# A change to a kernel

A Trainium2 kernel in Tile for eight cores. Each change is traced through the code before it is run; then its result is given, and at the end why.

## The inputs

From the reference program:

~~~python
D_MODEL = 1024
BATCH = 1
SEQ = 256
DEPTH = 2
CHUNK = 64
N_A = DEPTH // 2
N_B = DEPTH - N_A
D_FF = 2816
GMLP_WIDTH = 4 * D_MODEL
GMLP_HALF = GMLP_WIDTH // 2
GMLP_WINDOW = 128
GMLP_GROUPS = 8
GMLP_GROUP_DIM = GMLP_HALF // GMLP_GROUPS
N_HEADS = 16
HEAD_DIM = D_MODEL // N_HEADS
LEFT_CHUNKS = 8
BAND = (LEFT_CHUNKS + 1) * CHUNK
LEFT_PAD = LEFT_CHUNKS * CHUNK
MAX_REL = 4 * CHUNK
N_REL = (CHUNK - 1) + MAX_REL + 1
ALPHA = (2.0 * DEPTH) ** 0.25
BETA = (8.0 * DEPTH) ** -0.25
LN_EPS = 1e-5
N_MOD = 9
kernel_name = "hybrid_gmlp_yoco_chunk_attention_encoder"
_drawn_inputs = setup_float32
def setup_float32(seed: int = 0) -> dict:
    key = jax.random.key(0)
    ks = jax.random.split(key, 24)
    D = D_MODEL
    f32 = jnp.float32
    nrm = lambda k, shape: jax.random.normal(k, shape, dtype=f32)
    v_scale = jnp.concatenate([jnp.ones((D,), f32), jnp.full((D,), BETA, f32)])
    return {
        "x": nrm(ks[0], (BATCH, SEQ, D)),
        "c": nrm(ks[1], (BATCH, D)),
        "w_ada": nrm(ks[2], (DEPTH, D, N_MOD * D)) * (0.1 * D ** -0.5),
        "b_ada": nrm(ks[3], (DEPTH, N_MOD * D)) * 0.01,
        "ln_g": 1.0 + 0.01 * nrm(ks[4], (DEPTH, 3, D)),
        "ln_b": 0.01 * nrm(ks[5], (DEPTH, 3, D)),
        "ffn_gu": nrm(ks[6], (DEPTH, 2, D, 2 * D_FF)) * D ** -0.5,
        "ffn_down": nrm(ks[7], (DEPTH, 2, D_FF, D)) * (BETA * D_FF ** -0.5),
        "gmlp_w_in": nrm(ks[8], (N_A, D, GMLP_WIDTH)) * D ** -0.5,
        "gmlp_b_in": 0.01 * nrm(ks[9], (N_A, GMLP_WIDTH)),
        "gmlp_ln_g": 1.0 + 0.01 * nrm(ks[10], (N_A, GMLP_HALF)),
        "gmlp_ln_b": 0.01 * nrm(ks[11], (N_A, GMLP_HALF)),
        "gmlp_w_s": nrm(ks[12], (N_A, GMLP_GROUPS, GMLP_WINDOW, GMLP_WINDOW)) * (0.5 * GMLP_WINDOW ** -0.5),
        "gmlp_b_s": 1.0 + 0.01 * nrm(ks[13], (N_A, GMLP_GROUPS, GMLP_WINDOW)),
        "gmlp_w_out": nrm(ks[14], (N_A, GMLP_HALF, D)) * (BETA * GMLP_HALF ** -0.5),
        "w_ada_kv": nrm(ks[15], (D, 2 * D)) * (0.1 * D ** -0.5),
        "b_ada_kv": 0.01 * nrm(ks[16], (2 * D,)),
        "w_kv": nrm(ks[17], (D, 2 * D)) * D ** -0.5 * v_scale[None, :],
        "attn_w_q": nrm(ks[18], (N_B, D, D)) * D ** -0.5,
        "attn_rel_bias": 0.5 * nrm(ks[19], (N_B, N_HEADS, N_REL)),
        "attn_w_o": nrm(ks[20], (N_B, D, D)) * (BETA * D ** -0.5),
    }
def setup_float32(seed=0):
    import zlib
    import numpy as np
    out = dict(_drawn_inputs(seed))
    spreads = {}
    factors = {'b_ada': 8.0,
     'gmlp_b_in': 8.0,
     'gmlp_ln_g': 64.0,
     'gmlp_ln_b': 64.0,
     'gmlp_b_s': 54.774,
     'w_ada_kv': 5.077,
     'b_ada_kv': 27.216,
     'attn_rel_bias': 4.599}
    for name, (base, spread) in spreads.items():
        noise = np.random.default_rng([zlib.crc32(name.encode()), seed]).standard_normal(out[name].shape)
        drawn = base * np.exp(spread * noise) if base else spread * noise
        out[name] = __import__('jax').numpy.asarray(drawn.astype(out[name].dtype))
    for name, factor in factors.items():
        out[name] = (out[name] * factor).astype(out[name].dtype)
    return out
def setup_inputs():
    return {k: jnp.asarray(v).astype(jnp.bfloat16) for k, v in setup_float32(0).items()}
~~~

## The kernel

This version passes the check below. Parts that the changes do not touch are left out, as marked.

~~~python
import concourse.bass as bass
from concourse import mybir
F32 = mybir.dt.float32
BF16 = mybir.dt.bfloat16
ALU = mybir.AluOpType
ACT = mybir.ActivationFunctionType
AX = mybir.AxisListType
C8 = ("core_a", "core_b", "hbm")
ALPHA = (2.0 * 2) ** 0.25
EPS = 1e-5
FC = (128, 128, 96)
FF = 352
OUTSTANDING = 3
WARM = (0, 0, 0)
def input_shard_spec():
    return {
        "ffn_down": (None, None, C8, None),
        "gmlp_ln_g": (None, C8),
        "gmlp_ln_b": (None, C8),
        "gmlp_w_s": (None, C8, None, None),
        "gmlp_b_s": (None, C8, None),
        "gmlp_w_out": (None, C8, None),
        "attn_w_q": (None, None, C8),
        "attn_rel_bias": (None, C8, None),
        "attn_w_o": (None, C8, None),
    }
def kernel(tc, ins, outs):
    nc = tc.nc
    out = outs[0]
    G = [list(range(8))]
    with tc.sbuf_pool(name="sb", bufs=1) as sb, tc.sbuf_pool(name="wk", bufs=2) as wk, tc.psum_pool(
        name="pa", bufs=4
    ) as pa, tc.psum_pool(name="pb", bufs=3) as pb, tc.psum_pool(name="pw", bufs=1) as pw:
        cnt = [0]
        def T(shape, dt, name="t"):
            cnt[0] += 1
            return sb.tile(shape, dt, name=f"{name}_{cnt[0]}")
        def R(shape, dt, slot):
            return sb.tile(shape, dt, name="slot_" + slot)
        def K(shape, dt, name):
            return wk.tile(shape, dt, name="k_" + name)
        def P():
            return pa.tile([128, 512], F32, name="mm")
        def PS():
            return pb.tile([128, 512], F32, name="st")
        queue = []
        def dma(out, in_):
            i = nc.sync.dma_start(out=out, in_=in_)
            if len(queue) >= OUTSTANDING:
                tc.add_manual_dep(
                    i.ins,
                    queue[-OUTSTANDING].ins.name,
                    mybir.DependencyInfo(mybir.DependencyClass.Sync, mybir.DependencyReason.DATA),
                    reason="pace",
                )
            queue.append(i)
            if later:
                o, a = later.pop(0)
                nc.sync.dma_start(out=o, in_=a)
            return i
        later = []
        def small(out, in_):
            later.append((out, in_))
        def rows(dst, r, ap, n):
            small(dst[r : r + n, :], ap.rearrange("(q p) -> q p", p=128))
# ... lines 66 to 89 left out
        def load_gu(l, i):
            wg = R([128, 8, 2, FF], BF16, "ada2" if l + i == 2 else f"gu{l}{i}")
            src = ins["ffn_gu"][l, i].rearrange("(k p) n -> p k n", p=128)
            for k in range(0, 8, 4):
                for t in range(2):
                    dma(wg[:, k : k + 4, t, :], src[:, k : k + 4, bass.ds(pid * FF + t * 2816, FF)])
            return wg
        def load_dn(l, i):
            wd = R([128, 3, 1024], BF16, "ada1" if l + i == 2 else f"dn{l}{i}")
            dsrc = ins["ffn_down"][l, i]
            for c in range(3):
                dma(wd[0 : FC[c], c, :], dsrc[c * 128 : c * 128 + FC[c]])
            return wd
        WG, WD = {}, {}
        WG[0, 0] = load_gu(0, 0)
        ada1 = R([128, 8, 7, 128], BF16, "ada1")
        v = ada1[:].rearrange("p k q n -> p k (q n)")
        for k in range(0, 8, 4):
            dma(v[:, k : k + 4, 0:384], w_ada[0][:, k : k + 4, bass.ds(pid * 384 + 2048, 384)])
        WD[0, 0] = load_dn(0, 0)
        w_in = T([128, 8, 2, 256], BF16, "win")
        src = ins["gmlp_w_in"][0].rearrange("(k p) n -> p k n", p=128)
        for k in range(0, 8, 4):
            for t in range(2):
                dma(w_in[:, k : k + 4, t, :], src[:, k : k + 4, bass.ds(pid * 256 + t * 2048, 256)])
        binv = T([128, 256], BF16, "binv")
        small(binv[:], ins["gmlp_b_in"][0][bass.ds(pid * 256 + 2048, 256)].unsqueeze(0).broadcast_to([128, 256]))
        ws = T([128, 128], BF16, "ws")
        small(ws[:], ins["gmlp_w_s"][0, 0])
# ... lines 119 to 126 left out
        w_out = T([128, 2, 1024], BF16, "wout")
# ... lines 128 to 130 left out
        WD[0, 1] = load_dn(0, 1)
# ... lines 132 to 136 left out
        WD[1, 0] = load_dn(1, 0)
# ... lines 138 to 155 left out
        w_o = R([128, 1, 1024], BF16, "ada0")
# ... lines 157 to 164 left out
        ident = T([128, 128], BF16, "ident")
# ... lines 166 to 183 left out
        nc.vector.memset(eps2[:, 1:2], 0.0)
        def table(func):
            nc.scalar.activation(dummy[:], nhalf[:], func)
        plan = {}
        def X(name, shape, dt):
            plan[name] = T(shape, dt, "rx")
# ... lines 190 to 194 left out
        for h in range(2):
            X(("zk", h), [128, 8, 128], BF16)
            X(("vst", h), [128, 8, 2], F32)
            for n in range(6):
                if n < 2:
                    X(("y", n, h), [128, 8, 131], BF16)
                    X(("z", n, h), [128, 8, 128], BF16)
                else:
                    plan["y", n, h] = plan["y", n - 2, h]
                    plan["z", n, h] = plan["z", n - 2, h]
                X(("q", n, h), [128, 8, 2], F32)
        names = list(plan)
        ET = mybir.EngineType
        order = tc.manual_schedule(engines={ET.PE, ET.Activation, ET.DVE})
        with tc.collective(replica_groups=G, shared_outs=[plan[n][:] for n in names], sems=len(names)) as cc, order:
            sem = dict(zip(names, cc.sems))
            def bcast(name, src):
                dst = plan[name]
                cc.remote_dma_broadcast_einops(dst[:], src, remote_sem=sem[name], repeat="R p f -> S p R f")
                cc.wait_inc(sem[name], 16, acquire=[dst[:]])
                return dst
            def a2a(name, src):
                dst = plan[name]
                cc.remote_dma_broadcast_einops(dst[:], src, remote_sem=sem[name], rearrange="R P S F -> S P R F")
                cc.wait_inc(sem[name], 16, acquire=[dst[:]])
                return dst
            pr = pb.tile([128, 128], BF16, name="st")
            nc.tensor.transpose(pr[:, 0:10], ra[0:10, :], ident[0:10, 0:10])
            ca = T([128, 8], BF16, "ca")
            nc.scalar.activation(ca[:], pr[:, 0:8], ACT.Silu)
            b0 = T([128, 2], F32, "b0")
            nc.vector.tensor_copy(b0[:], pr[:, 8:10])
            sx = T([128, 2], F32, "sx")
            junk = T([128, 1024], BF16, "junk")
            for h in range(2):
                nc.scalar.activation(junk[:], xt[:, h, :], ACT.Copy, scale=ALPHA / 8, accum_out=sx[:, h : h + 1])
            scratch = pw.tile([128, 512], F32, name="scratch")
            wsrc = T([128, 512], BF16, "wsrc")
            nc.vector.memset(wsrc[:], 0.0)
            def warm(n):
                for _ in range(n):
                    nc.tensor.matmul(scratch[:], lhsT=ident[:], rhs=wsrc[:], start=True, stop=True)
            def modmm(ps, o0, w, nq, q0=0):
                for q in range(nq):
                    for k in range(8):
                        nc.tensor.matmul(ps[:, o0 + q : o0 + q + 1], lhsT=w[:, k, (q0 + q) * 128 : (q0 + q + 1) * 128], rhs=ca[:, k : k + 1],
                                         start=k == 0, stop=k == 7)
            psx = []
            def transpose_x(h):
                ps = [pa.tile([128, 4, 128], BF16, name="mm") for _ in range(2)]
                for k in range(8):
                    nc.tensor.transpose(ps[k // 4][:, k % 4, :], xt[:, h, k * 128 : (k + 1) * 128], ident[:])
                psx.append(ps)
            xo = T([128, 2, 128], BF16, "xo")
            transpose_x(0)
            transpose_x(1)
            ps = PS()
            modmm(ps, 0, ada0, 2)
            m0 = T([128, 2], F32, "m0")
            nc.vector.tensor_tensor(m0[:], ps[:, 0:2], b0[:], ALU.add)
# ... lines 255 to 263 left out
            def modulate(h):
                for k in range(4):
                    nc.vector.tensor_scalar(h0[h][:, k, :], psx[h][0][:, k, :], M0[:, 8 + k : 9 + k], M0[:, k : k + 1], ALU.mult, ALU.add)
                    c = 4 + k
                    nc.scalar.activation(h0[h][:, c, :], psx[h][1][:, k, :], ACT.Identity, scale=M0[:, 8 + c : 9 + c], bias=M0[:, c : c + 1])
            def own_x():
                nc.vector.tensor_copy(xo[:], xt[:, :, bass.ds(pidv * 128, 128)])
                for h in range(2):
                    p = PS()
                    nc.tensor.matmul(p[:, 0:128], lhsT=xo[:, h, :], rhs=ident[:], start=True, stop=True)
                    nc.vector.tensor_scalar(ax[h][:], p[:, 0:128], ALPHA, None, ALU.mult)
            MOD = T([128, 18, 8], F32, "MOD")
# ... lines 276 to 278 left out
            SB = T([128, 6], F32, "SB")
            lg = cv[:, 0:48].rearrange("p (n c) -> p n c", c=8)
            lb = cv[:, 48:96].rearrange("p (n c) -> p n c", c=8)
            A, B, GB = {}, {}, {}
            def vectors():
                pc = pb.tile([128, 128], BF16, name="st")
# ... lines 285 to 297 left out
            def mods(group):
                w, q0, nq, c0, m0_ = {"A": (ada1, 0, 3, 96, 0), "B": (ada1, 3, 4, 99, 3), "C": (ada2, 0, 3, 105, 9),
                                      "D": (ada2, 3, 6, 108, 12)}[group]
                ps = PS()
                modmm(ps, 0, w[:].rearrange("p k q n -> p k (q n)"), nq, q0)
                ntot = nq
                if group == "B":
                    modmm(ps, 4, vkv, 2)
                    ntot = 6
                ms = T([128, ntot], F32, "ms")
                nc.vector.tensor_tensor(ms[:], ps[:, 0:ntot], cv[:, c0 : c0 + ntot], ALU.add)
                r = bcast("mod" + group, ms[:])
                def rest():
                    nc.vector.tensor_copy(MOD[:, m0_ : m0_ + nq, :].rearrange("p m c -> p (m c)").rearrange("p (r q) -> p r q", r=8), r[:, :, 0:nq])
                    if group == "B":
                        nc.vector.tensor_copy(MOD[:, 7:9, :].rearrange("p m c -> p (m c)").rearrange("p (r q) -> p r q", r=8), r[:, :, 4:6])
                    cl = {"A": [(0, 0, 1)], "B": [(1, 1, 4), ("kv", 2, 7)], "C": [(2, 2, 9)], "D": [(3, 3, 12), (4, 4, 15)]}[group]
                    for key, n, j in cl:
                        a = T([128, 1], F32, "A")
                        b = T([128, 8], F32, "B")
                        b16 = T([128, 8], BF16, "B16")
                        nc.vector.scalar_tensor_tensor(a[:], MOD[:, j + 1, bass.ds(pidv, 1)], 1.0, lg[:, n, bass.ds(pidv, 1)], ALU.add, ALU.mult)
                        nc.vector.scalar_tensor_tensor(b[:], MOD[:, j + 1, :], 1.0, lb[:, n, :], ALU.add, ALU.mult)
                        nc.vector.tensor_tensor(b16[:], b[:], MOD[:, j, :], ALU.add)
                        A[key], B[key] = a, b16
                return rest
            done = set()
            def scaled_ax(n, h):
                if (n, h) in done:
                    return
                done.add((n, h))
                nc.scalar.activation(axA[h][:], ax[h][:], ACT.Copy, scale=A[n][:])
                if n == 2:
                    nc.scalar.activation(axK[h][:], ax[h][:], ACT.Copy, scale=A["kv"][:])
            def gates(n, nk, w, rows_):
                j = {0: 0, 1: 3, 2: 6, 3: 11, 4: 14, 5: 17}[n]
                f = 1.0 if n in (1, 4) else 0.5
                g16 = K([128, 8], BF16, "g16")
                nc.vector.tensor_scalar(g16[:], MOD[:, j, :], f, f, ALU.mult, ALU.add)
                gb = K([128, 1024], BF16, "gb")
                for q in range(2):
                    pg = PS()
                    for d in range(4):
                        k = q * 4 + d
                        nc.tensor.matmul(pg[:, d * 128 : (d + 1) * 128], lhsT=g16[:, k : k + 1].broadcast_to([128, 128]), rhs=ident[:],
                                         start=True, stop=True)
                    nc.scalar.activation(gb[:, q * 512 : (q + 1) * 512], pg[:], ACT.Copy)
                if n > 0:
                    for c in range(nk):
                        m = rows_[c]
                        nc.vector.tensor_tensor(w[0:m, c, 512:1024], w[0:m, c, 512:1024], gb[0:m, 512:1024], ALU.mult)
                GB[n] = gb
            BIAS = {}
            def prep_ffn(key, l, i):
                wg = WG[l, i]
                ps = PS()
                for t in range(2):
                    for c in range(3):
                        w = FC[c]
                        for k in range(8):
                            nc.tensor.matmul(ps[0:w, t * 3 + c : t * 3 + c + 1], lhsT=wg[:, k, t, c * 128 : c * 128 + w],
                                             rhs=B[key][:, k : k + 1], start=k == 0, stop=k == 7)
                bi = T([128, 6], F32, "bi")
                nc.vector.tensor_copy(bi[:].rearrange("p (t c) -> p t c", t=2)[:, :, 0:2], ps[:, 0:6].rearrange("p (t c) -> p t c", t=2)[:, :, 0:2])
                nc.vector.tensor_copy(bi[0:96].rearrange("p (t c) -> p t c", t=2)[:, :, 2:3], ps[0:96, 0:6].rearrange("p (t c) -> p t c", t=2)[:, :, 2:3])
                BIAS[l, i] = bi
            def rstd(n, qr):
                v = K([128, 2], F32, "v1")
                nc.vector.reduce_sum(v[:], qr[:].rearrange("p r s -> p s r"), axis=AX.X)
                r = K([128, 1], F32, "r1")
                nc.gpsimd.tensor_tensor(r[:], v[:, 0:1], nhalf[:], ALU.pow)
                return r, v
            def start_st(n, r, v):
                st = K([128, 3], F32, "st3")
                nc.scalar.activation(st[:, 2:3], v[:, 1:2], ACT.Identity, scale=r[:], bias=SB[:, n : n + 1])
                return st
            def rstd_bc(r):
                pr = PS()
                nc.tensor.matmul(pr[:, 0:128], lhsT=r[:].broadcast_to([128, 128]), rhs=identf[:], start=True, stop=True)
                rbt = K([128, 128], F32, "rbt")
                nc.vector.tensor_copy(rbt[:], pr[:, 0:128])
                return rbt
            def residual(n, h, z, rbt):
                xn = K([128, 128], F32, "xn")
                nc.vector.scalar_tensor_tensor(xn[:], z[:], own[:, n : n + 1], rbt[:], ALU.mult, ALU.mult)
                nc.scalar.activation(ax[h][:], xn[:], ACT.Identity, bias=own[:, 6 + n : 7 + n])
                if n + 1 in A and (n + 1 != 2 or "kv" in A):
                    scaled_ax(n + 1, h)
            def finish(n, h, st, nk, lhs, rhs):
                warm(WARM[1])
                pd = [P(), P()]
                for c in range(nk):
                    for q in range(2):
                        nc.tensor.matmul(pd[q][:], lhsT=lhs(c), rhs=rhs(c, q), start=c == 0, stop=c == nk - 1)
                yield
                ys = K([128, 8, 131], BF16, "ys")
                gb = GB[n]
                pv = [p[:].rearrange("p (a b) -> p a b", a=4) for p in pd]
                gv = gb[:].rearrange("p (a b) -> p a b", a=8)
                nc.vector.scalar_tensor_tensor(ys[:, 0:4, 0:128], pv[0], 1.0, gv[:, 0:4], ALU.mult, ALU.mult, accum_out=st[:, 0:1])
                if n == 0:
                    nc.vector.scalar_tensor_tensor(ys[:, 4:8, 0:128], pv[1], 1.0, gv[:, 4:8], ALU.mult, ALU.mult, accum_out=st[:, 1:2])
                else:
                    nc.scalar.activation(ys[:, 4:8, 0:128], pv[1], ACT.Copy, accum_out=st[:, 1:2])
                nc.vector.tensor_copy(ys[:, :, 128:131], st[:].unsqueeze(1).broadcast_to([128, 8, 3]))
                yr = a2a(("y", n, h), ys[:])
                yield
                warm(WARM[0])
                py = PS()
                nm = K([128, 1], BF16, "nm")
                with nc.allow_low_precision("mean"):
                    nc.vector.reduce_sum(nm[:], yr[:, :, 128:131], axis=AX.XY)
                for r in range(8):
                    nc.tensor.matmul(py[:, 0:128], lhsT=yr[:, r, 0:128], rhs=ident[:], start=r == 0, stop=False)
                nc.tensor.matmul(py[:, 0:128], lhsT=nm[:].broadcast_to([128, 128]), rhs=identm[:], start=False, stop=True)
                yield
                scaled_ax(n, h)
                zs = K([128, 128], BF16, "zs")
                nc.vector.scalar_tensor_tensor(zs[:], py[:, 0:128], A[n][:], axA[h][:], ALU.mult, ALU.add)
                zr = bcast(("z", n, h), zs[:])
                yield
                z = K([128, 128], BF16, "z")
                nc.vector.tensor_tensor(z[:], py[:, 0:128], ax[h][:], ALU.add)
                z2 = K([128, 128], BF16, "z2")
                nc.vector.tensor_tensor(z2[:], z[:], z[:], ALU.mult)
                pq = PS()
                nc.tensor.matmul(pq[:, 1:2], lhsT=z[:], rhs=ga16[:, n : n + 1], start=True, stop=True)
                nc.tensor.matmul(pq[:, 0:1], lhsT=z2[:], rhs=mean16[:], start=True, stop=True)
                sq = K([128, 2], F32, "sq")
                nc.vector.tensor_tensor(sq[:], pq[:, 0:2], eps2[:], ALU.add)
                qr = bcast(("q", n, h), sq[:])
                if n == 2:
                    zk = K([128, 128], BF16, "zk")
                    nc.vector.scalar_tensor_tensor(zk[:], py[:, 0:128], A["kv"][:], axK[h][:], ALU.mult, ALU.add)
                    at["zk", h] = bcast(("zk", h), zk[:])
                yield
                return z, zr, qr
            def ffn(n, l, i, h, z, zr, qr):
                wg, wd = WG[l, i], WD[l, i]
                act = K([128, 3, 128], BF16, "act")
                if n > 0:
                    r, v = rstd(n - 1, qr)
                def mm(c):
                    w = FC[c]
                    pg = P()
                    for t in range(2):
                        for k in range(8):
                            nc.tensor.matmul(pg[0:w, t * 128 : (t + 1) * 128], lhsT=wg[:, k, t, c * 128 : c * 128 + w], rhs=zr[:, k, :],
                                             start=k == 0, stop=k == 7)
                    return pg
                sg, t2 = {}, {}
                def epi1(c, pg):
                    w = FC[c]
                    sg[c] = K([128, 128], F32, "sg")
                    if n == 0:
                        t2[c] = pg[:, 128:256]
                        nc.scalar.activation(sg[c][0:w, :], pg[0:w, 0:128], ACT.Silu)
                    else:
                        t = K([128, 2, 128], F32, "t2")
                        nc.vector.tensor_tensor(t[0:w], pg[0:w, 0:256].rearrange("p (a b) -> p a b", a=2),
                                                rbt[0:w].unsqueeze(1).broadcast_to([w, 2, 128]), ALU.mult)
                        nc.scalar.activation(sg[c][0:w, :], t[0:w, 0, :], ACT.Silu, bias=BIAS[l, i][0:w, c : c + 1])
                        t2[c] = t[:, 1, :]
                def epi2(c):
                    w = FC[c]
                    if n == 0:
                        nc.vector.tensor_tensor(act[0:w, c, :], t2[c][0:w], sg[c][0:w, :], ALU.mult)
                    else:
                        nc.vector.scalar_tensor_tensor(act[0:w, c, :], t2[c][0:w], BIAS[l, i][0:w, 3 + c : 4 + c], sg[c][0:w, :], ALU.add, ALU.mult)
                warm(WARM[2])
                pg = [mm(0), mm(1)]
                if n > 0:
                    rbt = rstd_bc(r)
                epi1(0, pg[0])
                epi1(1, pg[1])
                yield
                pg.append(mm(2))
                yield
                epi2(0)
                epi2(1)
                yield
                epi1(2, pg[2])
                if n > 0:
                    st = start_st(n - 1, r, v)
                else:
                    st = K([128, 3], F32, "st3")
                    nc.scalar.activation(st[:, 2:3], sx[:, h : h + 1], ACT.Copy)
                yield
                epi2(2)
                if n > 0:
                    if n == 3:
                        at["r", h], at["rbt", h] = r, rbt
                    residual(n - 1, h, z, rbt)
                yield
                return (yield from finish(n, h, st, 3, lambda c: act[0 : FC[c], c, :], lambda c, q: wd[0 : FC[c], c, q * 512 : (q + 1) * 512]))
            gm = {}
            def prep_gmlp():
                pt = pb.tile([128, 128], BF16, name="st")
                nc.tensor.transpose(pt[:], ws[:], ident[:])
                wsT = T([128, 128], BF16, "wsT")
                nc.vector.tensor_copy(wsT[:], pt[:])
                nc.vector.memset(wsT[64:128, 0:64], 0.0)
                gm["wsT"] = wsT
                ps = PS()
                nc.tensor.matmul(ps[:, 0:128], lhsT=on16[:], rhs=wsT[:], start=True, stop=True)
                E = T([128, 2, 128], F32, "E")
                for t in range(2):
                    nc.vector.scalar_tensor_tensor(E[:, t, :], ps[:, 0:128], cv[:, 118 + t : 119 + t], bsb[:], ALU.mult, ALU.add)
                gm["E"] = E
            def prep_gmlp2():
                Bb = B[0]
                ps = PS()
                for t in range(2):
                    for k in range(8):
                        nc.tensor.matmul(ps[:, t : t + 1], lhsT=w_in[:, k, 0, t * 128 : (t + 1) * 128], rhs=Bb[:, k : k + 1],
                                         start=k == 0, stop=k == 7)
                bu = T([128, 2], F32, "bu")
                nc.vector.tensor_tensor(bu[:], ps[:, 0:2], cv[:, 114:116], ALU.add)
                pv = PS()
                for k in range(8):
                    nc.tensor.matmul(pv[:, 0:256], lhsT=Bb[:, k : k + 1].broadcast_to([128, 128]), rhs=w_in[:, k, 1, :], start=k == 0, stop=k == 7)
                bv = T([128, 256], F32, "bv")
                nc.vector.tensor_tensor(bv[:], pv[:, 0:256], binv[:], ALU.add)
                gm["bu"], gm["bv"] = bu, bv
            def gmlp(h, z, zr, qr):
# ... lines 523 to 536 left out
                for t in range(2):
                    for k in range(8):
                        nc.tensor.matmul(pu[:, t * 128 : (t + 1) * 128], lhsT=w_in[:, k, 0, t * 128 : (t + 1) * 128], rhs=zr[:, k, :],
                                         start=k == 0, stop=k == 7)
                yield
                nc.vector.tensor_tensor(u[:], pu[:, 0:256].rearrange("p (a b) -> p a b", a=2), rbt[:].unsqueeze(1).broadcast_to([128, 2, 128]), ALU.mult)
                for t in range(2):
                    nc.scalar.activation(u[:, t, :], u[:, t, :], ACT.Gelu, bias=gm["bu"][:, t : t + 1])
                yield
                yield
                residual(0, h, z, rbt)
                st = start_st(0, rr, v1)
                yield
                s2 = K([128, 2], F32, "s2")
                nc.vector.reduce_sum(s2[:], sa[:].rearrange("p r s -> p s r"), axis=AX.X)
                var = K([128, 1], F32, "var")
                nc.vector.scalar_tensor_tensor(var[:], s2[:, 0:1], -1.0 / 2048, s2[:, 0:1], ALU.mult, ALU.mult)
                nc.vector.tensor_scalar(var[:], var[:], s2[:, 1:2], 0.0, ALU.add, ALU.max)
                nc.vector.tensor_scalar(var[:], var[:], 1.0 / 2048, EPS, ALU.mult, ALU.add)
                r = K([128, 1], F32, "vr")
                nc.gpsimd.tensor_tensor(r[:], var[:], nhalf[:], ALU.pow)
                mv = K([128, 1], F32, "mv")
                nc.vector.tensor_scalar(mv[:], s2[:, 0:1], 1.0 / 2048, None, ALU.mult)
                vn = K([128, 256], BF16, "vn")
                nc.vector.tensor_scalar(vn[:], v[:], mv[:], r[:], ALU.subtract, ALU.mult)
                us = K([128, 2, 128], BF16, "us")
                pss = P()
                for t in range(2):
                    nc.tensor.matmul(pss[:, t * 128 : (t + 1) * 128], lhsT=vn[:, t * 128 : (t + 1) * 128], rhs=gm["wsT"][:], start=True, stop=True)
                s1 = K([128, 2, 128], F32, "s1")
                for t in range(2):
                    nc.vector.scalar_tensor_tensor(s1[:, t, :], pss[:, t * 128 : (t + 1) * 128], cv[:, 116 + t : 117 + t], gm["E"][:, t, :], ALU.mult, ALU.add)
                nc.vector.tensor_tensor(us[:], s1[:], u[:], ALU.mult)
                yield
                return (yield from finish(1, h, st, 2, lambda c: us[:, c, :], lambda c, q: w_out[:, c, q * 512 : (q + 1) * 512]))
            kT = [T([128, 128], BF16, "kT") for _ in range(2)]
            vt = [T([128, 128], BF16, "vt") for _ in range(2)]
            at = {}
            def prep_kv():
                Bb = B["kv"]
                ps = PS()
                for k in range(8):
                    nc.tensor.matmul(ps[:, 0:1], lhsT=w_kv[:, k, 0, :], rhs=Bb[:, k : k + 1], start=k == 0, stop=k == 7)
                bk = T([128, 1], F32, "bk")
                nc.vector.tensor_copy(bk[:], ps[:, 0:1])
                pv = PS()
                for k in range(8):
                    nc.tensor.matmul(pv[:, 0:128], lhsT=Bb[:, k : k + 1].broadcast_to([128, 128]), rhs=w_kv[:, k, 1, :], start=k == 0, stop=k == 7)
                bv = T([128, 128], F32, "bvv")
                nc.vector.tensor_copy(bv[:], pv[:, 0:128])
                at["bk"], at["bv"] = bk, bv
            def kv(h):
                zr, rr, rbt = at["zk", h], at["r", h], at["rbt", h]
                pk = P()
                for k in range(8):
                    nc.tensor.matmul(pk[:, 0:128], lhsT=w_kv[:, k, 0, :], rhs=zr[:, k, :], start=k == 0, stop=k == 7)
                for k in range(8):
                    nc.tensor.matmul(pk[:, 128:256], lhsT=zr[:, k, :], rhs=w_kv[:, k, 1, :], start=k == 0, stop=k == 7)
                kk = K([128, 128], F32, "kk")
                nc.vector.tensor_tensor(kk[:], pk[:, 0:128], rbt[:], ALU.mult)
                nc.scalar.activation(kT[h][:], kk[:], ACT.Identity, bias=at["bk"][:])
                nc.vector.scalar_tensor_tensor(vt[h][:], pk[:, 128:256], rr[:], at["bv"][:], ALU.mult, ALU.add)
            def prep_q():
                Bb = B[3]
                ps = PS()
                for k in range(8):
                    nc.tensor.matmul(ps[:, 0:1], lhsT=w_q[:, k, :], rhs=Bb[:, k : k + 1], start=k == 0, stop=k == 7)
                bq = T([128, 1], F32, "bq")
                nc.vector.tensor_scalar(bq[:], ps[:, 0:1], 0.125, None, ALU.mult)
                at["bq"] = bq
            def attn(h, z, zr, qr):
# ... lines 608 to 640 left out
                for e in range(2):
                    t = K([128, 2, 128], BF16, "pT")
                    pp = pa.tile([128, nb, 128], BF16, name="mm")
# ... lines 644 to 646 left out
                    nc.vector.reciprocal(sm[e][:], sm[e][:])
                    pT.append(t)
                yield
                po = PS()
                for e in range(2):
                    es = slice(e * 64, e * 64 + 64)
# ... lines 653 to 655 left out
                for e in range(2):
                    es = slice(e * 64, e * 64 + 64)
                    nc.vector.tensor_scalar(o[:, es], po[:, es], sm[e][:], None, ALU.mult)
                yield
                pt = pb.tile([128, 128], BF16, name="st")
                nc.tensor.transpose(pt[:], o[:], ident[:])
                oT = K([128, 128], BF16, "oT")
                nc.vector.tensor_copy(oT[:], pt[:])
                residual(3, h, z, rbt)
                yield
                return (yield from finish(4, h, st, 1, lambda c: oT[:], lambda c, q: w_o[:, 0, q * 512 : (q + 1) * 512]))
            def final(h, z, zr, qr):
                r, v = rstd(5, qr)
                pf = pa.tile([128, 8, 128], BF16, name="mm")
                for k in range(8):
                    nc.tensor.transpose(pf[:, k, :], zr[:, k, :], ident[:])
                o = K([128, 1024], BF16, "out")
                pv = pf[:].rearrange("p a b -> p (a b)")
                nc.vector.scalar_tensor_tensor(o[:, 0:512], pv[:, 0:512], r[:], bb[:, 0:512], ALU.mult, ALU.add)
                nc.sync.dma_start(out=out[0, h * 128 : (h + 1) * 128, 0:512], in_=o[:, 0:512])
                o2 = K([128, 512], F32, "o2")
                nc.scalar.activation(o2[:], pv[:, 512:1024], ACT.Copy, scale=r[:])
                nc.vector.tensor_tensor(o[:, 512:1024], o2[:], bb[:, 512:1024], ALU.add)
                nc.sync.dma_start(out=out[0, h * 128 : (h + 1) * 128, 512:1024], in_=o[:, 512:1024])
                yield
            def stream(h):
                s = yield from ffn(0, 0, 0, h, None, h0[h], None)
                s = yield from gmlp(h, *s)
                s = yield from ffn(2, 0, 1, h, *s)
                s = yield from ffn(3, 1, 0, h, *s)
                s = yield from attn(h, *s)
                s = yield from ffn(5, 1, 1, h, *s)
                yield from final(h, *s)
            S = [stream(0), stream(1)]
            rest = {}
            def a():
                next(S[0])
            def b():
                next(S[1])
            def m(g):
                rest[g] = mods(g)
            def gate_ffn(n, l, i):
                gates(n, 3, WD[l, i], FC)
            def window(x, y, mid=(), end=()):
                y()
                y()
                for f in mid:
                    f()
                x()
                x()
                y()
                x()
                y()
                x()
                y()
                x()
                for f in end:
                    f()
            modulate(0)
# ... lines 715 to 724 left out
            a()
            rest["A"]()
            gate_ffn(0, 0, 0)
            a()
            b()
            b()
            b()
            b()
            a()
            a()
            a()
            b()
            b()
            prep_gmlp()
            prep_gmlp2()
            table(ACT.Gelu)
            a()
            a()
            b()
            a()
            b()
            m("B")
            a()
            b()
            a()
            rest["B"]()
            gates(1, 2, w_out, (128, 128))
            window(b, a, mid=[lambda: prep_ffn(1, 0, 1), lambda: gate_ffn(2, 0, 1)], end=[lambda: table(ACT.Silu)])
            window(a, b, end=[lambda: m("C")])
            window(b, a, mid=[lambda: rest["C"](), lambda: prep_ffn(2, 1, 0), lambda: gate_ffn(3, 1, 0)])
            window(a, b, mid=[prep_kv], end=[lambda: m("D"), lambda: kv(0)])
            WG[1, 1] = load_gu(1, 1)
            WD[1, 1] = load_dn(1, 1)
            window(b, a, mid=[lambda: rest["D"](), prep_q, lambda: gates(4, 1, w_o, (128,))], end=[lambda: kv(1), lambda: table(ACT.Exp)])
            window(a, b)
            window(b, a, mid=[lambda: prep_ffn(4, 1, 1), lambda: gate_ffn(5, 1, 1)], end=[lambda: table(ACT.Silu)])
            window(a, b)
            window(b, a)
            a()
            b()
            b()
            b()
# ... lines 767 to 770 left out
~~~

## The check

Each version is built for the chip and then run in the instruction-level simulator with its race detector on. The run must end, and the outputs must be finite and agree with the reference within bounds. A version can fail by a data race, a semaphore race, a deadlock, NaN or inf, wrong values, a read of memory that it has not written, or a refusal by the build. The simulator fills memory that was never written with NaN and refuses most reads of bytes that still belong to an earlier tile. Tile gives a tile its slot at its first write; tiles of one tag take their slots in the order in which the code first writes them, while other ready work may be reordered; a deadlock over slots is found when the kernel is built.

## Change 1, to the kernel above

~~~diff
--- before.py
+++ after.py
@@ -8,7 +8,7 @@
 C8 = ("core_a", "core_b", "hbm")
 ALPHA = (2.0 * 2) ** 0.25
 EPS = 1e-5
-FC = (128, 128, 96)
+CS = (0, 128, 224)
 FF = 352
 OUTSTANDING = 3
 WARM = (0, 0, 0)
@@ -30,7 +30,7 @@
     G = [list(range(8))]
     with tc.sbuf_pool(name="sb", bufs=1) as sb, tc.sbuf_pool(name="wk", bufs=2) as wk, tc.psum_pool(
         name="pa", bufs=4
-    ) as pa, tc.psum_pool(name="pb", bufs=3) as pb, tc.psum_pool(name="pw", bufs=1) as pw:
+    ) as pa, tc.psum_pool(name="pb", bufs=4) as pb:
         cnt = [0]
         def T(shape, dt, name="t"):
             cnt[0] += 1
@@ -97,8 +97,10 @@
         def load_dn(l, i):
             wd = R([128, 3, 1024], BF16, "ada1" if l + i == 2 else f"dn{l}{i}")
             dsrc = ins["ffn_down"][l, i]
-            for c in range(3):
-                dma(wd[0 : FC[c], c, :], dsrc[c * 128 : c * 128 + FC[c]])
+            nc.gpsimd.memset(wd[0:32, 2, :], 0.0)
+            for c in range(2):
+                dma(wd[:, c, :], dsrc[c * 128 : c * 128 + 128])
+            dma(wd[32:128, 2, :], dsrc[256:352])
             return wd
         WG, WD = {}, {}
         WG[0, 0] = load_gu(0, 0)
@@ -205,7 +207,7 @@
                 X(("q", n, h), [128, 8, 2], F32)
         names = list(plan)
         ET = mybir.EngineType
-        order = tc.manual_schedule(engines={ET.PE, ET.Activation, ET.DVE})
+        order = tc.manual_schedule(engines={ET.PE, ET.Activation, ET.DVE, ET.Pool})
         with tc.collective(replica_groups=G, shared_outs=[plan[n][:] for n in names], sems=len(names)) as cc, order:
             sem = dict(zip(names, cc.sems))
             def bcast(name, src):
@@ -228,10 +230,10 @@
             junk = T([128, 1024], BF16, "junk")
             for h in range(2):
                 nc.scalar.activation(junk[:], xt[:, h, :], ACT.Copy, scale=ALPHA / 8, accum_out=sx[:, h : h + 1])
-            scratch = pw.tile([128, 512], F32, name="scratch")
             wsrc = T([128, 512], BF16, "wsrc")
             nc.vector.memset(wsrc[:], 0.0)
             def warm(n):
+                scratch = PS() if n else None
                 for _ in range(n):
                     nc.tensor.matmul(scratch[:], lhsT=ident[:], rhs=wsrc[:], start=True, stop=True)
             def modmm(ps, o0, w, nq, q0=0):
@@ -329,38 +331,44 @@
                 nc.scalar.activation(axA[h][:], ax[h][:], ACT.Copy, scale=A[n][:])
                 if n == 2:
                     nc.scalar.activation(axK[h][:], ax[h][:], ACT.Copy, scale=A["kv"][:])
-            def gates(n, nk, w, rows_):
+            def gates(n, nk, w):
                 j = {0: 0, 1: 3, 2: 6, 3: 11, 4: 14, 5: 17}[n]
                 f = 1.0 if n in (1, 4) else 0.5
                 g16 = K([128, 8], BF16, "g16")
                 nc.vector.tensor_scalar(g16[:], MOD[:, j, :], f, f, ALU.mult, ALU.add)
                 gb = K([128, 1024], BF16, "gb")
-                for q in range(2):
-                    pg = PS()
-                    for d in range(4):
-                        k = q * 4 + d
-                        nc.tensor.matmul(pg[:, d * 128 : (d + 1) * 128], lhsT=g16[:, k : k + 1].broadcast_to([128, 128]), rhs=ident[:],
-                                         start=True, stop=True)
-                    nc.scalar.activation(gb[:, q * 512 : (q + 1) * 512], pg[:], ACT.Copy)
-                if n > 0:
-                    for c in range(nk):
-                        m = rows_[c]
-                        nc.vector.tensor_tensor(w[0:m, c, 512:1024], w[0:m, c, 512:1024], gb[0:m, 512:1024], ALU.mult)
                 GB[n] = gb
+                pg = pb.tile([128, 8, 128], BF16, name="st")
+                for k in range(8):
+                    nc.tensor.transpose(pg[:, k, :], g16[:, k : k + 1].broadcast_to([128, 128]), ident[:])
+                def part(q):
+                    nc.scalar.activation(gb[:, q * 512 : (q + 1) * 512], pg[:, q * 4 : q * 4 + 4, :].rearrange("p a b -> p (a b)"), ACT.Copy)
+                if n == 0:
+                    part(0)
+                    part(1)
+                    return
+                late.append(lambda: part(1))
+                late.append(lambda: part(0))
+                def fold(c):
+                    nc.vector.tensor_tensor(w[:, c, 512:1024], w[:, c, 512:1024], gb[:, 512:1024], ALU.mult)
+                for c in range(nk):
+                    late.append(lambda c=c: fold(c))
             BIAS = {}
             def prep_ffn(key, l, i):
                 wg = WG[l, i]
                 ps = PS()
                 for t in range(2):
                     for c in range(3):
-                        w = FC[c]
                         for k in range(8):
-                            nc.tensor.matmul(ps[0:w, t * 3 + c : t * 3 + c + 1], lhsT=wg[:, k, t, c * 128 : c * 128 + w],
+                            nc.tensor.matmul(ps[:, t * 3 + c : t * 3 + c + 1], lhsT=wg[:, k, t, CS[c] : CS[c] + 128],
                                              rhs=B[key][:, k : k + 1], start=k == 0, stop=k == 7)
                 bi = T([128, 6], F32, "bi")
-                nc.vector.tensor_copy(bi[:].rearrange("p (t c) -> p t c", t=2)[:, :, 0:2], ps[:, 0:6].rearrange("p (t c) -> p t c", t=2)[:, :, 0:2])
-                nc.vector.tensor_copy(bi[0:96].rearrange("p (t c) -> p t c", t=2)[:, :, 2:3], ps[0:96, 0:6].rearrange("p (t c) -> p t c", t=2)[:, :, 2:3])
                 BIAS[l, i] = bi
+                late.append(lambda: nc.vector.tensor_copy(bi[:], ps[:, 0:6]))
+            late = []
+            def flush():
+                while late:
+                    late.pop(0)()
             def rstd(n, qr):
                 v = K([128, 2], F32, "v1")
                 nc.vector.reduce_sum(v[:], qr[:].rearrange("p r s -> p s r"), axis=AX.X)
@@ -383,7 +391,7 @@
                 nc.scalar.activation(ax[h][:], xn[:], ACT.Identity, bias=own[:, 6 + n : 7 + n])
                 if n + 1 in A and (n + 1 != 2 or "kv" in A):
                     scaled_ax(n + 1, h)
-            def finish(n, h, st, nk, lhs, rhs):
+            def finish(n, h, st, nk, lhs, rhs, post):
                 warm(WARM[1])
                 pd = [P(), P()]
                 for c in range(nk):
@@ -401,6 +409,7 @@
                     nc.scalar.activation(ys[:, 4:8, 0:128], pv[1], ACT.Copy, accum_out=st[:, 1:2])
                 nc.vector.tensor_copy(ys[:, :, 128:131], st[:].unsqueeze(1).broadcast_to([128, 8, 3]))
                 yr = a2a(("y", n, h), ys[:])
+                post()
                 yield
                 warm(WARM[0])
                 py = PS()
@@ -438,32 +447,29 @@
                 if n > 0:
                     r, v = rstd(n - 1, qr)
                 def mm(c):
-                    w = FC[c]
                     pg = P()
                     for t in range(2):
                         for k in range(8):
-                            nc.tensor.matmul(pg[0:w, t * 128 : (t + 1) * 128], lhsT=wg[:, k, t, c * 128 : c * 128 + w], rhs=zr[:, k, :],
+                            nc.tensor.matmul(pg[:, t * 128 : (t + 1) * 128], lhsT=wg[:, k, t, CS[c] : CS[c] + 128], rhs=zr[:, k, :],
                                              start=k == 0, stop=k == 7)
                     return pg
                 sg, t2 = {}, {}
                 def epi1(c, pg):
-                    w = FC[c]
                     sg[c] = K([128, 128], F32, "sg")
                     if n == 0:
                         t2[c] = pg[:, 128:256]
-                        nc.scalar.activation(sg[c][0:w, :], pg[0:w, 0:128], ACT.Silu)
+                        nc.scalar.activation(sg[c][:], pg[:, 0:128], ACT.Silu)
                     else:
                         t = K([128, 2, 128], F32, "t2")
-                        nc.vector.tensor_tensor(t[0:w], pg[0:w, 0:256].rearrange("p (a b) -> p a b", a=2),
-                                                rbt[0:w].unsqueeze(1).broadcast_to([w, 2, 128]), ALU.mult)
-                        nc.scalar.activation(sg[c][0:w, :], t[0:w, 0, :], ACT.Silu, bias=BIAS[l, i][0:w, c : c + 1])
+                        nc.vector.tensor_tensor(t[:], pg[:, 0:256].rearrange("p (a b) -> p a b", a=2),
+                                                rbt[:].unsqueeze(1).broadcast_to([128, 2, 128]), ALU.mult)
+                        nc.scalar.activation(sg[c][:], t[:, 0, :], ACT.Silu, bias=BIAS[l, i][:, c : c + 1])
                         t2[c] = t[:, 1, :]
                 def epi2(c):
-                    w = FC[c]
                     if n == 0:
-                        nc.vector.tensor_tensor(act[0:w, c, :], t2[c][0:w], sg[c][0:w, :], ALU.mult)
+                        nc.vector.tensor_tensor(act[:, c, :], t2[c], sg[c][:], ALU.mult)
                     else:
-                        nc.vector.scalar_tensor_tensor(act[0:w, c, :], t2[c][0:w], BIAS[l, i][0:w, 3 + c : 4 + c], sg[c][0:w, :], ALU.add, ALU.mult)
+                        nc.vector.scalar_tensor_tensor(act[:, c, :], t2[c], BIAS[l, i][:, 3 + c : 4 + c], sg[c][:], ALU.add, ALU.mult)
                 warm(WARM[2])
                 pg = [mm(0), mm(1)]
                 if n > 0:
@@ -487,9 +493,9 @@
                 if n > 0:
                     if n == 3:
                         at["r", h], at["rbt", h] = r, rbt
-                    residual(n - 1, h, z, rbt)
-                yield
-                return (yield from finish(n, h, st, 3, lambda c: act[0 : FC[c], c, :], lambda c, q: wd[0 : FC[c], c, q * 512 : (q + 1) * 512]))
+                yield
+                return (yield from finish(n, h, st, 3, lambda c: act[:, c, :], lambda c, q: wd[:, c, q * 512 : (q + 1) * 512],
+                                          lambda: residual(n - 1, h, z, rbt) if n > 0 else None))
             gm = {}
             def prep_gmlp():
                 pt = pb.tile([128, 128], BF16, name="st")
@@ -544,7 +550,6 @@
                     nc.scalar.activation(u[:, t, :], u[:, t, :], ACT.Gelu, bias=gm["bu"][:, t : t + 1])
                 yield
                 yield
-                residual(0, h, z, rbt)
                 st = start_st(0, rr, v1)
                 yield
                 s2 = K([128, 2], F32, "s2")
@@ -568,7 +573,8 @@
                     nc.vector.scalar_tensor_tensor(s1[:, t, :], pss[:, t * 128 : (t + 1) * 128], cv[:, 116 + t : 117 + t], gm["E"][:, t, :], ALU.mult, ALU.add)
                 nc.vector.tensor_tensor(us[:], s1[:], u[:], ALU.mult)
                 yield
-                return (yield from finish(1, h, st, 2, lambda c: us[:, c, :], lambda c, q: w_out[:, c, q * 512 : (q + 1) * 512]))
+                return (yield from finish(1, h, st, 2, lambda c: us[:, c, :], lambda c, q: w_out[:, c, q * 512 : (q + 1) * 512],
+                                          lambda: residual(0, h, z, rbt)))
             kT = [T([128, 128], BF16, "kT") for _ in range(2)]
             vt = [T([128, 128], BF16, "vt") for _ in range(2)]
             at = {}
@@ -661,9 +667,9 @@
                 nc.tensor.transpose(pt[:], o[:], ident[:])
                 oT = K([128, 128], BF16, "oT")
                 nc.vector.tensor_copy(oT[:], pt[:])
-                residual(3, h, z, rbt)
-                yield
-                return (yield from finish(4, h, st, 1, lambda c: oT[:], lambda c, q: w_o[:, 0, q * 512 : (q + 1) * 512]))
+                yield
+                return (yield from finish(4, h, st, 1, lambda c: oT[:], lambda c, q: w_o[:, 0, q * 512 : (q + 1) * 512],
+                                          lambda: residual(3, h, z, rbt)))
             def final(h, z, zr, qr):
                 r, v = rstd(5, qr)
                 pf = pa.tile([128, 8, 128], BF16, name="mm")
@@ -695,17 +701,20 @@
             def m(g):
                 rest[g] = mods(g)
             def gate_ffn(n, l, i):
-                gates(n, 3, WD[l, i], FC)
-            def window(x, y, mid=(), end=()):
+                gates(n, 3, WD[l, i])
+            def window(x, y, mid=(), gap=(), end=()):
                 y()
                 y()
+                flush()
                 for f in mid:
                     f()
                 x()
                 x()
                 y()
+                y()
                 x()
-                y()
+                for f in gap:
+                    f()
                 x()
                 y()
                 x()
@@ -733,31 +742,20 @@
             a()
             a()
             a()
-            b()
-            b()
             prep_gmlp()
             prep_gmlp2()
             table(ACT.Gelu)
-            a()
-            a()
-            b()
-            a()
-            b()
-            m("B")
-            a()
-            b()
-            a()
-            rest["B"]()
-            gates(1, 2, w_out, (128, 128))
-            window(b, a, mid=[lambda: prep_ffn(1, 0, 1), lambda: gate_ffn(2, 0, 1)], end=[lambda: table(ACT.Silu)])
-            window(a, b, end=[lambda: m("C")])
-            window(b, a, mid=[lambda: rest["C"](), lambda: prep_ffn(2, 1, 0), lambda: gate_ffn(3, 1, 0)])
-            window(a, b, mid=[prep_kv], end=[lambda: m("D"), lambda: kv(0)])
+            window(a, b, gap=[lambda: m("B")], end=[lambda: rest["B"](), lambda: gates(1, 2, w_out)])
+            flush()
+            window(b, a, gap=[lambda: prep_ffn(1, 0, 1), lambda: gate_ffn(2, 0, 1)], end=[lambda: table(ACT.Silu)])
+            window(a, b, gap=[lambda: m("C")])
+            window(b, a, mid=[lambda: rest["C"]()], gap=[lambda: prep_ffn(2, 1, 0), lambda: gate_ffn(3, 1, 0)])
+            window(a, b, gap=[prep_kv], end=[lambda: m("D"), lambda: kv(0)])
             WG[1, 1] = load_gu(1, 1)
             WD[1, 1] = load_dn(1, 1)
-            window(b, a, mid=[lambda: rest["D"](), prep_q, lambda: gates(4, 1, w_o, (128,))], end=[lambda: kv(1), lambda: table(ACT.Exp)])
-            window(a, b)
-            window(b, a, mid=[lambda: prep_ffn(4, 1, 1), lambda: gate_ffn(5, 1, 1)], end=[lambda: table(ACT.Silu)])
+            window(b, a, mid=[lambda: rest["D"]()], gap=[prep_q, lambda: gates(4, 1, w_o)], end=[lambda: kv(1), lambda: table(ACT.Exp)])
+            window(a, b, gap=[lambda: prep_ffn(4, 1, 1)])
+            window(b, a, gap=[lambda: gate_ffn(5, 1, 1)], end=[lambda: table(ACT.Silu)])
             window(a, b)
             window(b, a)
             a()
~~~

### Trace

1. Hunks in order.
 - `FC` becomes `CS = (0, 128, 224)`.
 - `pw` goes and `pb` has 4 buffers.
 - `load_dn` adds a Pool memset of `wd[0:32, 2, :]` and loads rows 256:352 into partitions 32:128.
 - `ET.Pool` joins the manual order.
 - `warm` takes its scratch from `PS()`.
 - `gates` uses eight BF16 transposes into one `st` tile, with copies and folds queued in `late`.
 - `prep_ffn` runs full width and queues its copy; `flush` drains `late`.
 - `finish` takes `post`, called after `a2a`.
 - `ffn` uses 128 rows throughout.
 - `residual` moves into `post` in `ffn`, `gmlp` and `attn`.
 - `window` is reordered, with `flush` and `gap`.
 - The driver's tail is rearranged.

2. Does the overlapped third chunk count anything twice? It takes columns 224..351, so `act[:, 2, :]` rows 0..31 repeat hidden units 224..255, already in chunk 1 rows 96..127. Partitions 0:32 of `wd[:, 2]` are zero, so they add 0. Rows 32..127 are units 256..351 and meet `dsrc[256:352]`. Since 224 + 128 = 352 = FF, the slice stays inside `wg`. The bias columns use the same `CS`, with index t*3+c on both sides. The sum is the same, and every byte of `wd` is written.

3. Does the memset collide in the reused slot? Only `load_dn(1, 1)` uses `ada1`. Its memset is now the first write, after `kv(0)` in program order. The last readers of the old `ada1` are the matmuls of `mods("B")`, several windows earlier. Pool in order meets nothing that waits on later work. Memset and DMA touch disjoint partitions, and Pool writes SBUF only.

4. PSUM space: 4 + 4 banks is 8, against 4 + 3 + 1 before. `pg` of [128, 8, 128] BF16 is 2048 bytes, one bank.

5. Are the transposes right? The input is `g16[:, k:k+1]` broadcast along the free axis; its transpose has value g16[j,k] at column j in every row, which is what the old matmul with `ident` gave. Output dtype equals input dtype, unit step, even runs, aligned: the form in which the Trainium skill's PSUM page has every element land at its own address. A transpose clears the bank's bits, but this tile owns the bank and nothing accumulates there. ACT reads it as a contiguous 512-element half.

6. Segment counts. `ffn` has five yields of its own (mm0/1 with epi1; mm2; epi2; epi1(2) and `st`; epi2(2)), then `finish` five (pd; ys and a2a; py; z; q): ten. Both old and new windows advance each stream by 5: new is y y, x x, y y, x, gap, x, y, x. The preamble gives the same totals: a 5 + 5 = 10, b 4 + 5 = 9, as in the old list. Lines 715 to 724 and parts of `gmlp` and `attn` are left out, so absolute positions are inferred: the alternating windows put y in segments 6..10 while x does 1..5.

7. Can the held `ps` and `pg` starve `st`? Take the second window, `window(b, a, gap=[prep_ffn, gate_ffn])`. y6, y7 use `pa`; x1 and x2 finish their `st` use; y8 takes `py`, live until y10. The gap adds `ps` and `pg`: 3 live. x4 here takes none; y10 takes `pq`: 4, exactly the pool. After y10 `py` and `pq` go. x5 uses `pss` from `pa`. The next window runs y6 and y7 with no `st` tile, then `flush` reads `ps` and `pg`. Peak is 4, no deadlock.

8. Other gaps. `prep_q` and `prep_kv` release at once, as does `m`. With `prep_ffn(4, 1, 1)` held, attention's x4 takes `po` beside `ps` and `py`: 3, and `po` is read within its segment; y10 then makes `pq` at most the third. `gate_ffn(5, 1, 1)` is alike. The left-out part of `attn` is not settled, but the hold begins only after x3.

9. Is anything read before its queued write? `BIAS[0, 1]` and `GB[2]` are queued in the second window and flushed in the third after y7, before x1 of `ffn(2)` uses the bias; the folded weights are read at segment 6, one window later. Stage 3 repeats this. `gates(1)` is flushed directly after the first window, ahead of stream a's `finish(1)`. Bias 5 is flushed one window before `ffn(5)`, gate 5 in its first window before its segment 6. Within `late`, `part(1)` precedes each fold, and `lambda c=c` binds the chunk.

10. `gb` has two buffers. gb(2)'s first write comes after stream b's segment 7 of stage 1, the last read of gb(1); gb(0) ended earlier. The same holds for 3, 4 and 5.

11. Does moving `residual` leave an old `ax`? `post` runs in segment 7; `scaled_ax(n, h)` and `zs` come in 9, `z` in 10. Nothing reads `ax[h]` between the old and new places. If `A[n]` is not ready in `post`, the guard skips it and segment 9 does it: for n = 2, `rest["C"]` is in `mid`, before y9. For stage 3 `rest["D"]` is likewise in `mid`.

12. Longer lives of `rbt` and `z`, each with two buffers. rbt(n, a) is last read at y7, and rbt(n+1, a) is first written a window later; only rbt(n, b) lies between. `kv(0)` and `kv(1)` read theirs at the ends of the windows that make them. z(n, a) is read in segment 7, and z(n+1, a) is written in segment 10. At most two live.

13. Mods order: `rest["B"]` precedes `gates(1)`; groups C and D are received before gates 3, 4 and 5. Aliased `y` and `z` receives keep their chain, since each stream's sends stay in the same sequence. Sends still precede their own waits in program order, so ordering Pool adds no cycle.

14. Weighing: no fault follows from the printed lines. The riskiest access is the pair of `st` tiles held across a window end; the fourth buffer, with `flush()` placed right after `y(); y()`, closes it. The hidden parts of `attn` and the builder's acceptance of a broadcast transpose input leave the remaining doubt. The forecast is a pass.

Verdict before the run: it passes the check (chance of passing: 82 in 100).

### Result

The version passed the check.

## Why change 1 passed

A near version deadlocked:

~~~text
concourse.bass_interp.DeadlockException: Deadlock detected!
Tile slot_ada2_1598 (needed by I-1599, InstDMACopy from kernel.py::48) is waiting for a slot of tag 'slot_ada2' (without tag= or offset=, a tile's tag is its name) of pool 'sb' (bufs=1); all of that tag's slots are held by slot_ada2_178.
Tile st_989 (needed by I-990, InstMatmult from kernel.py::435) is waiting for a slot of tag 'st' (without tag= or offset=, a tile's tag is its name) of pool 'pb' (bufs=3); all of that tag's slots are held by st_920, st_973, st_978.
If the tiles on a line above must be live at the same time, raise bufs= for their tag or give some of them another tag.
[cut]
~~~

From that version to this one (the hunks that bear on the fault; one other is left out):

~~~diff
--- before.py
+++ after.py
@@ -31,5 +31,5 @@
     with tc.sbuf_pool(name="sb", bufs=1) as sb, tc.sbuf_pool(name="wk", bufs=2) as wk, tc.psum_pool(
         name="pa", bufs=4
-    ) as pa, tc.psum_pool(name="pb", bufs=3) as pb, tc.psum_pool(name="pw", bufs=1) as pw:
+    ) as pa, tc.psum_pool(name="pb", bufs=4) as pb:
         cnt = [0]
         def T(shape, dt, name="t"):
@@ -339,17 +339,15 @@
                 gb = K([128, 1024], BF16, "gb")
                 GB[n] = gb
+                pg = pb.tile([128, 8, 128], BF16, name="st")
+                for k in range(8):
+                    nc.tensor.transpose(pg[:, k, :], g16[:, k : k + 1].broadcast_to([128, 128]), ident[:])
                 def part(q):
-                    pg = PS()
-                    for d in range(4):
-                        k = q * 4 + d
-                        nc.tensor.matmul(pg[:, d * 128 : (d + 1) * 128], lhsT=g16[:, k : k + 1].broadcast_to([128, 128]), rhs=ident[:],
-                                         start=True, stop=True)
-                    return lambda: nc.scalar.activation(gb[:, q * 512 : (q + 1) * 512], pg[:], ACT.Copy)
+                    nc.scalar.activation(gb[:, q * 512 : (q + 1) * 512], pg[:, q * 4 : q * 4 + 4, :].rearrange("p a b -> p (a b)"), ACT.Copy)
                 if n == 0:
-                    part(0)()
-                    part(1)()
+                    part(0)
+                    part(1)
                     return
-                late.append(part(1))
-                late.append(part(0))
+                late.append(lambda: part(1))
+                late.append(lambda: part(0))
                 def fold(c):
                     nc.vector.tensor_tensor(w[:, c, 512:1024], w[:, c, 512:1024], gb[:, 512:1024], ALU.mult)
~~~

The riskiest place is the `st` tag. `prep_ffn` leaves `ps`, and `gates` leaves `pg`, unread until `flush()` in the next `window`, while `finish` still has to write `pq` and its DVE readers stand before that flush in manual order.

The near version ran the matmuls of both `part` calls when building `late`, so three tiles waited there with `bufs=3`. The ids fit exactly: `st_920` is `ps` (48 matmuls follow, then `bi`, `g16`, its instruction and `gb`), `st_973` and `st_978` are the two `pg` tiles, four matmuls each. Two ids in stream b's fourth segment and four in `z` and `z2` lead to `st_989`, so it is `pq`. It waits for a slot that only later instructions release. The `slot_ada2` line is likely a consequence: the last readers of `slot_ada2_178`, in `mods("D")`, sit behind the blocked matmul.

The passing code holds one `pg` of 2048 bytes and has `bufs=4`. The need peaks at four where `n == 2`: `zk` reads `py` after `pq`, so `ps`, `pg`, `py` and `pq` are live together. One `pg` with three slots would stall there (not run).

The rule, from the message: a tile needs a slot no earlier tile holds.

On a chip. No chip run of this version is shown, and a pass in the simulator leaves that open.

The trace in hindsight. The forecast was right. Step 7 decided it: it counted the `st` tiles held across the gap against the four buffers. One number in it is false: for the second window it says "y10 takes `pq`: 4, exactly the pool". There `n` is 1, and `z`, the last reader of `py`, must finish before the first matmul into `pq`, so three suffice. Four are needed in the fourth window, where `n == 2` and `zk` reads `py` later. Its safe conclusion still holds. Steps 6, 7 and 8 rested partly on left-out lines of the driver, `gmlp` and `attn`; the near version's ids support the positions in steps 6 and 7. The pass settles the doubt over the builder accepting a broadcast transpose input.

To carry over. When a change postpones the readers of PSUM tiles to a later flush, count every tile of that tag held until the flush together with those the instructions in between must write, and find the stage with the latest last reader.
